# A change to a kernel

A Trainium2 kernel in raw Bass. Each change is traced through the code before it is run; then its result is given, and at the end why.

## The inputs

From the reference program:

~~~python
D_MODEL = 2048
BATCH = 1
SEQ = 256
DEPTH = 1
CHUNK = 64
Q_BLOCK = 128
N_MIXERS = 3
RMS_EPS = 1e-6
SB_HEADS = 16
SB_HEAD_DIM = D_MODEL // SB_HEADS
HG_HEADS = 16
HG_KEY_DIM = D_MODEL // HG_HEADS
HG_VAL_DIM = D_MODEL // HG_HEADS
HG_WIDTH = HG_HEADS * HG_KEY_DIM
MLA_HEADS = 16
MLA_NOPE = 128
MLA_ROPE = 64
MLA_V = 128
MLA_Q_RANK = 768
MLA_KV_RANK = 512
ROPE_THETA = 10000.0
D_FF = 4 * D_MODEL
N_META = 16
POOL_WIDTH = D_MODEL
POOL_WINDOWS = (2, 4, 8, 16)
N_POOL_GROUPS = len(POOL_WINDOWS)
POOL_GROUP = POOL_WIDTH // N_POOL_GROUPS
CONV_WIDTH = D_MODEL
CONV_K = 3
N_BRANCHES = 2
FFN_HIDDEN = ((8 * D_MODEL // 3 + 255) // 256) * 256
IN_PROJ_WIDTH = POOL_WIDTH + 3 * CONV_WIDTH + N_BRANCHES * D_MODEL
EPS = 1e-6
_drawn_inputs = setup_inputs
def setup_inputs(seed=0):
    out = dict(first_inputs(seed))
    for name, value in second_inputs(seed + 1).items():
        if name != "x":
            out[name + "_2"] = value
    return out
def setup_inputs(seed=0):
    import zlib
    import numpy as np
    out = dict(_drawn_inputs(seed))
    spreads = {}
    factors = {'norm_mix': 2.962,
     'norm_mix_g_2': 2.971,
     'b_gate_2': 8.0,
     'pool_scale_2': 31.704,
     'norm_ffn_g_2': 15.14,
     'norm_final_g_2': 7.751,
     'norm_mlp': 3.129}
    for name, (base, spread) in spreads.items():
        noise = np.random.default_rng([zlib.crc32(name.encode()), seed]).standard_normal(out[name].shape)
        drawn = base * np.exp(spread * noise) if base else spread * noise
        out[name] = __import__('jax').numpy.asarray(drawn.astype(out[name].dtype))
    for name, factor in factors.items():
        out[name] = (out[name] * factor).astype(out[name].dtype)
    return out
~~~

## The kernel

This version passes the check below. Parts that the changes do not touch are left out, as marked.

~~~python
from contextlib import ExitStack
import concourse.bass as bass
from concourse import mybir
ALU = mybir.AluOpType
ACT = mybir.ActivationFunctionType
F32 = mybir.dt.float32
F32R = mybir.dt.float32r
P = 128
D = 2048
NT = D // P
T = 256
MT = T // P
M = 16
TW = M + T
HD = 128
HEADS = D // HD
GH = 4
KT = 4
PW = 512
JT = PW // P
CH = D // (KT * P)
D_FF = 4 * D
FFN = 5632
WINDOWS = (2, 4, 8, 16)
EPS = 1e-6
QK_SCALE = HD ** -0.5
RAW = 4
UK = 2
UNITS = KT // UK
SPLIT = 4
AHEAD = SPLIT
KINDS = {
    "x": dict(full=1, act=2, pool=1),
    "q": dict(full=1, act=1, pool=1),
    "k": dict(full=1, act=1, pool=1),
    "v": dict(full=1, act=1, pool=1),
    "attn": dict(full=1, act=1, pool=1, mid=1),
    "res": dict(full=1, act=2, pool=1, mid=1, sq=1),
    "resb": dict(full=1, act=3, pool=1, mid=2, sq=1),
    "res2": dict(full=1, act=3, pool=1, mid=3, sq=3),
    "add": dict(full=1, act=1, mid=1),
    "relu2": dict(full=1, act=2, pool=1, mid=2),
    "u0": dict(full=1, pool=2, mid=2),
    "u1": dict(full=1, pool=2, mid=3),
    "u2": dict(full=1, pool=2, mid=4),
    "u3": dict(full=1, pool=2, mid=5),
    "ga": dict(full=1, act=2, mid=2, pool=1),
    "pw": dict(full=1, mid=1),
    "gc": dict(full=1),
    "vv": dict(full=1, pool=5, mid=1),
    "gb": dict(full=1, act=2, pool=1, mid=2),
    "gbr": dict(full=1, act=2, mid=2),
    "co": dict(full=1, act=2, pool=1, mid=2),
    "gate": dict(full=1, act=2, pool=1, mid=1),
    "up": dict(full=1, act=2, pool=1, mid=2),
    "fin": dict(full=1, act=2, mid=4),
}
PAIRED = ("add", "relu2", "res2", "resb", "ga", "gb", "gbr", "co", "gate", "up")
WIDE = dict([(f"u{g}", (M + 1 - w) // 2 * 2) for g, w in enumerate(WINDOWS)] + [("gc", M - 2), ("vv", M - 2)])
NORM_AT = (2, 3, 5, 6)
NORM_CHUNK = 2
NAMES = ("chunk", "full", "act", "pool", "mid", "sq")
class Panel:
    def __init__(self, kind, weight, row0, col, chunks=CH, tile0=0, src=None, needs=None):
        self.kind, self.weight, self.row0, self.col = kind, weight, row0, col
        self.chunks, self.tile0, self.src, self.needs = chunks, tile0, src, needs
class Stage:
    def __init__(self, name, iters, panels, index=None, norm=None, order=None, attn=None):
        self.name, self.iters, self.panels, self.norm = name, iters, panels, norm
        self.order = order or [(k, c) for k, p in enumerate(panels) for c in range(p.chunks)]
        self.attn = attn
        self.index = index or (lambda i, k: i * len(panels) + k)
def attn_steps(st, q):
    if st.attn is None:
        return []
    steps = [(g, st.attn + q - (8 * g + 4)) for g in range(HEADS // GH)]
    return [(g, s) for g, s in steps if 0 <= s <= 8]
def attn_over(st, q):
    return st.attn is None or st.attn + q - (8 * (HEADS // GH - 1) + 4) > 8
class Counts:
    def __init__(self):
        self.n = {k: 0 for k in NAMES}
        self.i, self.per = None, None
    def at(self, name, more=0):
        v = self.n[name] + more
        return v if self.i is None else self.i * self.per[name] + v
    def enter(self, stage, i):
        self.i = i
        self.start = dict(self.n)
        self.per = {k: 0 for k in NAMES}
        for p in stage.panels:
            self.per["chunk"] += p.chunks
            for k, v in KINDS[p.kind].items():
                self.per[k] += v
    def leave(self, stage):
        self.i = None
        for k in NAMES:
            assert self.n[k] == self.start[k] + self.per[k], (stage.name, k)
            self.n[k] = self.start[k] + stage.iters * self.per[k]
    def event(self, kind):
        for k, v in KINDS[kind].items():
            self.n[k] += v
def make_stages():
# ... lines 104 to 106 left out
    def add(name, iters, panels, makes=None, norm=None, index=None):
        assert norm is None or iters == 1
        stages.append(Stage(name, iters, panels, index, norm))
        made = []
        for i in range(iters):
            for p in panels:
                c.n["chunk"] += p.chunks
                c.event(p.kind)
                if makes and p.kind in makes:
                    made.append(c.n["pool"])
        ready[name] = made
        return made
    for _ in range(CH):
        c.event("x")
    ready["x"] = [c.n["pool"] - CH + 1 + j for j in range(CH)]
    add("q", 1, [Panel("q", "w_qkv", 0, lambda i, g=g: g * PW, src="A", needs="x") for g in range(4)], ("q",))
    kv = []
# ... lines 124 to 128 left out
    for kind in ("k", "v", "k", "attn", "v", "k", "attn", "v", "k", "attn", "v", "attn"):
        c.event(kind)
        if kind == "attn":
            o_ready.append(c.n["pool"])
    c.n["chunk"] += len(kv) * CH
    ready["kv"] = o_ready
    add("w_o", 1, [Panel("res", "w_o1", 0, lambda i, g=g: g * PW, src="B", needs="kv") for g in range(4)], ("res",))
    stages[-1].order = ([(0, 0), (0, 1), (0, 2), (1, 0), (1, 1), (1, 2), (0, 3), (1, 3)] +
                        [(k, ch) for k in (2, 3) for ch in range(CH)])
    stages[-1].attn = len(kv) * CH
    for f in range(D_FF // D):
        if f == 0:
# ... lines 141 to 150 left out
    def loop2(name, kind, weight, col0, src, needs=None, **kw):
        add(name, 2, [Panel(kind, weight, 0, lambda i, h=h: col0 + i * 2 * PW + h * PW, src=src, needs=needs)
                      for h in range(2)], (kind,), **kw)
    loop2("ga", "ga", "w_in", 4 * D, "A")
    add("pw", 1, [Panel("pw", "pool_w", g * PW, lambda i: 0, chunks=1, tile0=g * JT, src="B", needs="u")
                  for g in range(4)])
    loop2("gc", "gc", "w_in", 2 * D, "A")
# ... lines 158 to 162 left out
    def gate_up(name, d, n, j0=0, norm=None):
        return add(name, n, [Panel("gate", "w_gate_up", 0, lambda i: (d + i) * PW, src="B", needs="wo2"),
                             Panel("up", "w_gate_up", 0, lambda i: FFN + (d + i) * PW, src="B", needs="wo2")],
                   ("up",), norm=norm, index=lambda i, k: i + j0)
# ... lines 167 to 180 left out
def build(nc, x, meta, norm_mix, norm_mlp, final_norm, w_qkv, w_o1, w1, w2, norm_mix_2, w_in, b_gate,
          pool_w, pool_scale, conv_w, conv_out_w, w_o2, norm_ffn_2, w_gate_up, w_down, norm_final_2, out):
    stages, ready, n_chunks = make_stages()
    dram = dict(w_qkv=w_qkv[0], w_o1=w_o1[0], w1=w1[0], w2=w2[0], w_in=w_in,
                pool_w=pool_w.rearrange("g c n -> (g c) n"), conv_out_w=conv_out_w, w_o2=w_o2,
                w_gate_up=w_gate_up, w_down=w_down)
    with ExitStack() as ctx:
        top = [(nc.sbuf_base + 63) // 64 * 64]
        arena_bytes = 0
        def place(name, shape, dt=F32, at=None):
            size = 4
            for s in shape[1:]:
                size *= s
            size = (size + 31) // 32 * 32
            off = top[0] if at is None else at
            if at is None:
                top[0] += size
            return nc.alloc_sbuf_tensor_at(name, shape, dt, offset=off), off
        def sem(name):
            return ctx.enter_context(nc.semaphore(name))
# ... lines 201 to 207 left out
        full, _ = place("full", [P, JT, T])
# ... lines 209 to 222 left out
        region = top[0]
        za, _ = place("za", [P, NT, T])
        G, _ = place("G", [P, NT, TW])
        at = region
# ... lines 227 to 245 left out
        ctx.enter_context(nc.sbuf_tensor("arena", [P, arena_bytes // 4], F32))
        ps = ctx.enter_context(nc.psum_tensor("ps", [P, 8, 512], F32))
        V_MIX, V_MLP, V_FIN1, V_MIX2, V_FFN2, V_FIN2 = (NT * i for i in range(6))
        V_PS, V_BG, V_CV = 96, 96 + NT, 96 + 3 * NT
        raw_landed = [sem(f"raw_landed{s}") for s in range(RAW)]
        w_hi = sem("w_hi")
        w_lo = sem("w_lo")
        w_used = sem("w_used")
        full_ready = sem("full_ready")
        act_done = sem("act_done")
        pool_done = sem("pool_done")
        dve_mid = sem("dve_mid")
        sq_step = sem("sq_step")
        x_landed = [sem(f"x_landed{j}") for j in range(CH)]
        mix_landed = sem("mix_landed")
        vec_landed = sem("vec_landed")
# ... lines 262 to 271 left out
        vec_ready = sem("vec_ready")
        tr_done = sem("tr_done")
        meta_t = sem("meta_t")
        meta_step = sem("meta_step")
# ... lines 276 to 302 left out
        def cast(ap):
            return ap.bitcast(F32)
        def gain(v0, j):
            return vec[:, bass.ds(v0 + j * JT, JT)].unsqueeze(2).to_broadcast([P, JT, T])
        def rows(r, n):
            return r.unsqueeze(1).to_broadcast([P, JT, n])
        def tiles(buf, j, lo=0, n=T):
            return buf[:, bass.ds(j * JT, JT), lo:lo + n]
        def narrow(half):
            return ps[:, 4 * half:4 * half + 2, :].rearrange("p b (t n) -> p (b t) n", t=2)
        def paired(half, part):
            return ps[:, 4 * half:4 * half + 4, part * T:(part + 1) * T]
        def wide(half, lo):
            return ps[:, 4 * half:4 * half + 4, lo:TW]
        def x_bank(j):
            return ps[:, 2 + 4 * (j % 2):4 + 4 * (j % 2), :].rearrange("p b (t n) -> p (b t) n", t=2)
        def run(eng, counts, body):
            for st in stages:
                if st.iters == 1:
                    body(st, 0)
                else:
                    with eng.Fori(0, st.iters) as i:
                        counts.enter(st, i)
                        body(st, i)
                    counts.leave(st)
        @block.sync
        def _(sp):
            cnt = Counts()
            def load_x(j):
                cols = slice(j * PW, (j + 1) * PW)
                sp.dma_start(x_tok[:, :, cols], x[0, :, cols].rearrange("(m p) n -> p m n", p=P)
                             ).then_inc(x_landed[j], 16)
            def load_vectors():
                for v, r0 in ((norm_mix[0], V_MIX), (norm_mlp[0], V_MLP), (final_norm, V_FIN1), (norm_mix_2, V_MIX2), (norm_ffn_2, V_FFN2),
                              (norm_final_2, V_FIN2)):
                    sp.dma_start(gv[r0:r0 + NT, 0, :], v.rearrange("(t p) -> t p", p=P)).then_inc(vec_landed, 16)
                sp.dma_start(gv[0:NT, 1, :], pool_scale.rearrange("(t p) -> t p", p=P)).then_inc(vec_landed, 16)
                sp.dma_start(gv[NT:3 * NT, 1, :], b_gate.rearrange("(t p) -> t p", p=P)).then_inc(vec_landed, 16)
                sp.dma_start(gv[3 * NT:6 * NT, 1, :], conv_w.rearrange("k (t p) -> (k t) p", p=P)
                             ).then_inc(vec_landed, 16)
                sp.dma_start(meta_tok[:], meta).then_inc(meta_landed, 16)
            load_x(0)
            def body(st, i):
                for k, c in st.order:
                    p = st.panels[k]
                    src = dram[p.weight]
                    n = cnt.n["chunk"]
                    if 1 <= n < CH:
                        load_x(n)
                    if n == RAW:
                        load_vectors()
                    if st.iters > 1 or n >= RAW:
                        sp.wait_ge(w_lo, cnt.at("chunk", 1 - RAW) * UNITS)
                    r = p.row0 + c * KT * P
                    sp.dma_start(raw[:, n % RAW],
                                 src[r:r + KT * P, bass.ds(p.col(i), PW)].rearrange("(t p) n -> p t n", p=P)
                                 ).then_inc(raw_landed[n % RAW], 16)
                    cnt.n["chunk"] += 1
            def loops():
                for st in stages:
                    if st.iters == 1:
                        body(st, 0)
                    else:
                        with sp.Fori(0, st.iters) as i:
                            cnt.i = i
                            start = cnt.n["chunk"]
                            cnt.per = {"chunk": sum(p.chunks for p in st.panels)}
                            body(st, i)
                        cnt.i = None
                        cnt.n["chunk"] = start + st.iters * cnt.per["chunk"]
# ... lines 373 to 379 left out
        def unit_of(n, u):
            return (n * UNITS + u) % SPLIT
        def landed_count(cnt, ahead):
            n = cnt.n["chunk"] + ahead
            base = 16 * (n // RAW + 1)
            if cnt.i is None:
                return base
            assert cnt.per["chunk"] % RAW == 0
            return cnt.i * (16 * cnt.per["chunk"] // RAW) + base
        @block.scalar
        def _(act):
            cnt = Counts()
            act.dma_start(gm[:], norm_mix[0].rearrange("(t p) -> t p", p=P)).then_inc(mix_landed, 16)
            def split_hi(ahead=AHEAD // UNITS):
                n = cnt.n["chunk"] + ahead
                if n >= n_chunks:
                    return
                act.wait_ge(raw_landed[n % RAW], landed_count(cnt, ahead))
                for u in range(UNITS):
                    if cnt.i is not None or n * UNITS + u >= SPLIT:
                        act.wait_ge(w_used, cnt.at("chunk", ahead) * UNITS + (u + 1 - SPLIT))
                    act.activation(whi[:, unit_of(n, u)], raw[:, n % RAW, u * UK:(u + 1) * UK, :],
                                   ACT.Copy).then_inc(w_hi, 1)
            def operand(j):
                act.wait_ge(tr_done, j + 1)
                act.activation(tiles(h, j), x_bank(j), ACT.Copy).then_inc(act_done, 1)
                act.wait_ge(full_ready, cnt.at("full", 1))
                act.activation(tiles(a_hi, j, M), full[:], ACT.Copy).then_inc(act_done, 1)
                cnt.event("x")
            def token_squares(m):
                act.activation(x_sq[:, m, :], x_tok[:, m, :], ACT.Square,
                               accum_out=stat[:, m:m + 1]).then_inc(ssq_ready, 1)
            def cross_out(kind, half):
                if kind in PAIRED:
                    act.wait_ge(w_used, cnt.at("chunk") * UNITS)
                    act.wait_ge(full_ready, cnt.at("full"))
                    act.wait_ge(pool_done, cnt.at("pool"))
                    act.activation(full[:], paired(half, 1), ACT.Copy).then_inc(act_done, 1)
            def evac(kind, j):
                dst = {"q": tiles(b_hi, j), "k": k_hi[:], "v": v_hi[:], "res": tiles(a_hi, j, M),
                       "res2": tiles(a_hi, j, M), "up": tiles(a_hi, j, M), "relu2": tiles(b_hi, j), "co": tiles(a_hi, j, M), "resb": tiles(b_hi, j),
                       "gb": tiles(b_hi, j), "attn": tiles(b_hi, j)}
                if kind == "fin":
                    act.wait_ge(y_t, j + 1)
                    act.activation(o_tok[:, :, j * PW:(j + 1) * PW], ps[:, 2:4, :], ACT.Copy).then_inc(act_done, 1)
                    return
                if not KINDS[kind].get("act") or kind == "add":
                    return
                act.wait_ge(full_ready, cnt.at("full", 1))
                if kind == "ga":
                    act.activation(tiles(za, j), full[:], ACT.Sigmoid).then_inc(act_done, 1)
                elif kind == "gbr":
                    act.activation(tiles(G, j), full[:], ACT.Sigmoid).then_inc(act_done, 1)
                elif kind == "gate":
                    act.activation(S1[:, :, 0:T], U[:, :, 0:T], ACT.Sigmoid).then_inc(act_done, 1)
                else:
                    src = full[:].rearrange("p a b -> p (a b)").rearrange("p (a b) -> p a b", b=PW) if kind == "v" else full[:]
                    act.activation(dst[kind], src, ACT.Copy).then_inc(act_done, 1)
                if kind in ("res", "resb", "res2"):
                    act.wait_ge(sq_step, cnt.at("sq"))
                    act.activation(sqt, tiles(h, j), ACT.Square).then_inc(act_done, 1)
            def root(k):
                act.wait_ge(ms_ready, NORM_AT[k])
                act.activation(ms[:, 1, M:TW], ms[:, 0, M:TW], ACT.Sqrt).then_inc(root_ready, 1)
                if k == 1:
                    act.wait_ge(ms_ready, NORM_AT[k] + 1)
                    act.activation(ms[:, 1, :], ms[:, 0, :], ACT.Sqrt).then_inc(root_ready, 1)
            def weights_exp(g):
                act.wait_ge(arg_ready, g + 1)
                for b, hd in ((2, 0), (6, 2)):
                    last = act.activation(t1[:, hd:hd + 2, :], ps[:, b:b + 2, 0:3 * P], ACT.Exp)
                last.then_inc(a_exp, 1)
            def weights_hi(g):
                act.wait_ge(a_full, g + 1)
                act.activation(p_hi[:], t1[:], ACT.Copy).then_inc(aw_hi, 1)
            def softplus_ln(g):
                act.wait_ge(z_read, g + 1)
                act.activation(t1[:], t1[:], ACT.Exp).then_inc(act_chain, 1)
                act.wait_ge(act_chain, g + 1)
                act.activation(t1[:], t1[:], ACT.Ln, bias=1.0).then_inc(sp_ln, 1)
            def softplus_hi(g):
                act.wait_ge(sp_full, g + 1)
                act.activation(p_hi[:], t2[:], ACT.Copy).then_inc(sp_hi, 1)
            operand(0)
            split_hi(0)
            operand(1)
            split_hi(1)
            split_early = [False]
            def body(st, i):
                for q, (k, c) in enumerate(st.order):
                    p = st.panels[k]
                    if not split_early[0]:
                        split_hi()
                    split_early[0] = False
                    cnt.n["chunk"] += 1
                    if st.name == "q" and k == 0:
                        if c < 2:
                            operand(c + 2)
                        if c == 2:
                            for m in range(MT):
                                token_squares(m)
                            act.wait_ge(ms_ready, 1)
                            act.activation(stat[:, 4:6], stat[:, 2:4], ACT.Sqrt).then_inc(root_ready, 1)
                    if st.name == "q" and k == 1 and c == 2:
                        act.wait_ge(meta_step, 2)
                        act.activation(a_hi[:, :, 0:M], S1[:, 0, 0:NT * M].rearrange("p (t n) -> p t n", n=M),
                                       ACT.Copy).then_inc(meta_hi, 1)
                    if st.norm is not None and k == 0 and c == NORM_CHUNK:
                        root(st.norm)
                    if st.name == "dn_2" and k == 3 and c == 0:
                        act.activation(ms[:, 1, 0:2], ms[:, 0, 0:2], ACT.Sqrt)
                    for g, step in attn_steps(st, q):
                        if step == 7:
                            weights_hi(g)
                    if c == p.chunks - 1:
                        cross_out(p.kind, k % 2)
                        if p.kind == "fin":
                            act.wait_ge(dve_mid, cnt.at("mid", 1))
                            act.activation(sqt, tiles(h, k), ACT.Square).then_inc(act_done, 1)
                        if attn_over(st, q):
                            split_hi()
                            split_early[0] = True
                        evac(p.kind, k // 2 if p.kind in ("k", "v") else st.index(i, k))
                        cnt.event(p.kind)
                    for g, step in attn_steps(st, q):
                        if step == 2:
                            softplus_ln(g)
                        if step == 4:
                            softplus_hi(g)
                        if step == 6:
                            weights_exp(g)
                        if step == 8:
                            evac("attn", g)
                            cnt.event("attn")
# ... lines 514 to 516 left out
            act.wait_ge(col_ready, 1)
            act.wait_ge(act_done, cnt.at("act"))
            for half in range(2):
                cols = slice(half * (D // 2), (half + 1) * (D // 2))
                act.activation(o_tok[:, 1, cols], o_tok[:, 1, cols], ACT.Copy,
                               scale=stat[:, 1:2]).then_inc(scaled_act, 1)
        @block.vector
        def _(dve):
            cnt = Counts()
            mid = [0]
            def step(ins):
                mid[0] += 1
                ins.then_inc(dve_mid, 1)
                dve.wait_ge(dve_mid, cnt.at("mid", mid[0]))
            def split_lo(ahead=AHEAD // UNITS):
                n = cnt.n["chunk"] + ahead
                if n >= n_chunks:
                    return
                dve.wait_ge(raw_landed[n % RAW], landed_count(cnt, ahead))
                for u in range(UNITS):
                    dve.wait_ge(w_hi, cnt.at("chunk", ahead) * UNITS + (u + 1))
                    s = unit_of(n, u)
                    dve.tensor_tensor(wlo[:, s], raw[:, n % RAW, u * UK:(u + 1) * UK, :], cast(whi[:, s]),
                                      ALU.subtract).then_inc(w_lo, 1)
            dve.memset(ones[:], 1.0)
            dve.memset(acc[:], 0.0).then_inc(consts, 1)
            dve.wait_ge(vec_t, 1)
            dve.tensor_copy(vec[:, 0:NT], ps[:, 5, 0:NT]).then_inc(vec_ready, 1)
            dve.wait_ge(vec_ready, 1)
            def operand(j):
                dve.wait_ge(act_done, cnt.at("act", 1))
                if j > 0:
                    dve.wait_ge(pool_done, cnt.at("pool"))
                dve.tensor_tensor(full[:], tiles(h, j), gain(V_MIX, j), ALU.mult).then_inc(full_ready, 1)
                cnt.event("x")
            operand(0)
            split_lo(0)
            operand(1)
            split_lo(1)
            def vectors():
                dve.wait_ge(vec_t, 2)
                dve.tensor_copy(vec[:], ps[:, 7, T:T + 192]).then_inc(vec_ready, 1)
                dve.wait_ge(vec_ready, 2)
            def token_rms():
                dve.wait_ge(ssq_ready, 2)
                dve.tensor_scalar(stat[:, 2:4], stat[:, 0:2], 1.0 / D, EPS, ALU.mult, ALU.add).then_inc(ms_ready, 1)
                dve.wait_ge(root_ready, 1)
                dve.reciprocal(stat[:, 6:8], stat[:, 4:6]).then_inc(rstd_ready, 1)
                dve.wait_ge(rstd_ready, 1)
                for m in range(MT):
                    last = dve.tensor_scalar(S2[:, m, 0:P], ident[:], stat[:, 6 + m:7 + m], None, ALU.mult)
                last.then_inc(diag_ready, 1)
            def token_rows():
                dve.wait_ge(rr_mm, 1)
                dve.tensor_copy(rr[:, M:TW], ps[:, 7, 0:T]).then_inc(diag_ready, 1)
                dve.wait_ge(diag_ready, 2)
            def meta_operand():
# ... lines 574 to 601 left out
            def softplus_sum(g):
                dve.wait_ge(sp_ln, g + 1)
                dve.tensor_tensor(t2[:], t2[:], t1[:], ALU.add).then_inc(sp_raw, 1)
            def softplus_lo(g):
                dve.wait_ge(sp_hi, g + 1)
                dve.tensor_tensor(p_lo[:], t2[:], cast(p_hi[:]), ALU.subtract).then_inc(sp_lo, 1)
            def weights_lo(g):
                dve.wait_ge(aw_hi, g + 1)
                dve.tensor_tensor(p_lo[:], t1[:], cast(p_hi[:]), ALU.subtract).then_inc(aw_lo, 1)
            def attn_out(g):
                mid[0] = 0
                dve.wait_ge(o_ready, g + 1)
                dve.wait_ge(pool_done, cnt.at("pool"))
                dve.tensor_copy(full[:, 0:2, :], ps[:, 2:4, 0:T]).then_inc(dve_mid, 1)
                dve.tensor_copy(full[:, 2:4, :], ps[:, 6:8, 0:T]).then_inc(full_ready, 1)
                cnt.event("attn")
            def norm(k):
# ... lines 619 to 637 left out
            def evac(kind, half, j):
                mid[0] = 0
                dve.wait_ge(w_used, cnt.at("chunk") * UNITS)
                dve.wait_ge(full_ready, cnt.at("full"))
                dve.wait_ge(act_done, cnt.at("act", 1 if kind in PAIRED else 0))
                dve.wait_ge(pool_done, cnt.at("pool"))
                n = paired(half, 0) if kind in PAIRED else narrow(half)
                r = rows(rr[:, M:TW], T)
                if kind in PAIRED and kind not in ("add", "gate", "res2"):
                    step(dve.tensor_tensor(full[:], n, full[:], ALU.add))
                if kind == "q":
                    last = dve.scalar_tensor_tensor(out=full[:], in0=n, scalar=QK_SCALE, in1=r,
# ... lines 650 to 656 left out
                elif kind == "add":
                    step(dve.tensor_tensor(tiles(h, j), tiles(h, j), n, ALU.add))
                    last = dve.tensor_tensor(tiles(h, j), tiles(h, j), full[:], ALU.add)
                elif kind in ("res", "resb"):
                    step(dve.tensor_tensor(tiles(h, j), tiles(h, j), n if kind == "res" else full[:], ALU.add))
                    last = dve.tensor_tensor(full[:], tiles(h, j), gain(V_MLP if kind == "res" else V_FFN2, j), ALU.mult)
                elif kind == "res2":
                    dve.wait_ge(sq_step, cnt.at("sq"))
                    step(dve.tensor_tensor(U[:, :, 0:T], full[:], n, ALU.add))
                    step(dve.tensor_tensor(U[:, :, 0:T], tiles(h, j), U[:, :, 0:T], ALU.add))
                    step(dve.tensor_tensor(tiles(h, j), U[:, :, 0:T], gain(V_FIN1, j), ALU.mult))
                    last = dve.tensor_tensor(full[:], tiles(h, j), gain(V_MIX2, j), ALU.mult)
                elif kind == "relu2":
                    step(dve.tensor_tensor(full[:], full[:], r, ALU.mult))
                    last = dve.scalar_tensor_tensor(out=full[:], in0=full[:], scalar=0.0, in1=full[:],
                                                    op0=ALU.max, op1=ALU.mult)
                elif kind in ("u0", "u1", "u2", "u3"):
                    lo = WIDE[kind]
                    step(dve.tensor_tensor(U[:, :, lo:TW], wide(half, lo), rows(rr[:, lo:TW], TW - lo), ALU.mult))
                    src, bufs, w = U, [S1, S2], 1
                    while w < WINDOWS[j]:
                        lo += w
                        dst = bufs[0]
                        step(dve.tensor_tensor(dst[:, :, lo:TW], src[:, :, lo:TW], src[:, :, lo - w:TW - w], ALU.add))
                        src, bufs, w = dst, bufs[::-1], 2 * w
                    last = dve.scalar_tensor_tensor(out=full[:], in0=src[:, :, M:TW], scalar=1.0 / w,
                                                    in1=U[:, :, M:TW], op0=ALU.mult, op1=ALU.subtract)
                elif kind in ("ga", "gbr"):
                    step(dve.tensor_tensor(full[:], full[:], r, ALU.mult))
                    last = dve.tensor_tensor(full[:], full[:], gain(V_BG if kind == "ga" else V_BG + NT, j), ALU.add)
                elif kind == "pw":
                    step(dve.tensor_tensor(full[:], n, gain(V_PS, j), ALU.mult))
                    last = dve.tensor_tensor(tiles(za, j), tiles(za, j), full[:], ALU.mult)
                elif kind == "gc":
                    lo = WIDE[kind]
                    last = dve.tensor_tensor(tiles(G, j, lo, TW - lo), wide(half, lo), rows(rr[:, lo:TW], TW - lo),
                                             ALU.mult)
                elif kind == "vv":
                    lo = WIDE[kind]
                    step(dve.tensor_tensor(U[:, :, lo:TW], wide(half, lo), rows(rr[:, lo:TW], TW - lo), ALU.mult))
                    last = dve.tensor_tensor(U[:, :, lo:TW], U[:, :, lo:TW], tiles(G, j, lo, TW - lo), ALU.mult)
                elif kind == "gb":
                    step(dve.tensor_tensor(full[:], full[:], r, ALU.mult))
                    last = dve.tensor_tensor(full[:], full[:], tiles(G, j), ALU.mult)
                elif kind == "co":
                    step(dve.tensor_tensor(full[:], full[:], tiles(G, j), ALU.mult))
                    last = dve.tensor_tensor(full[:], full[:], tiles(za, j), ALU.add)
                elif kind == "gate":
                    step(dve.tensor_tensor(U[:, :, 0:T], n, full[:], ALU.add))
                    last = dve.tensor_tensor(U[:, :, 0:T], U[:, :, 0:T], r, ALU.mult)
                elif kind == "up":
                    step(dve.tensor_tensor(full[:], full[:], r, ALU.mult))
                    last = dve.tensor_tensor(full[:], full[:], S1[:, :, 0:T], ALU.mult)
                elif kind == "fin":
                    step(dve.tensor_tensor(tiles(h, j), tiles(h, j), n, ALU.add))
                    if j > 0:
                        dve.wait_ge(y_t, j)
                    last = dve.tensor_tensor(full[:], tiles(h, j), gain(V_FIN2, j), ALU.mult)
                last.then_inc(full_ready, 1)
                if kind == "fin":
                    dve.wait_ge(act_done, cnt.at("act", 1))
                    dve.wait_ge(tri_ready, 8)
                    step(dve.tensor_tensor(acc[:, 1:3, :], S2[:, 0:2, 0:T], S2[:, 2:4, 0:T], ALU.add))
                    step(dve.tensor_tensor(acc[:, 0, :], acc[:, 0, :], acc[:, 1, :], ALU.add))
                    step(dve.tensor_tensor(acc[:, 0, :], acc[:, 0, :], acc[:, 2, :], ALU.add))
            def body(st, i):
                for q, (k, c) in enumerate(st.order):
                    p = st.panels[k]
                    for g, s in attn_steps(st, q):
                        if s == 5:
                            softplus_lo(g)
                    split_lo()
                    cnt.n["chunk"] += 1
                    if st.name == "q" and k == 0:
                        if c < 2:
                            operand(c + 2)
                        if c == 2:
                            token_rms()
                        if c == 3:
                            token_rows()
                    if st.name == "q" and k == 1 and c == 2:
                        vectors()
                        meta_operand()
                    if st.norm is not None and k == 0 and c == NORM_CHUNK:
                        norm(st.norm)
                    if c == p.chunks - 1:
                        evac(p.kind, k % 2, k // 2 if p.kind in ("k", "v") else st.index(i, k))
                        cnt.event(p.kind)
                    for g, s in attn_steps(st, q):
                        if s == 1:
                            z_out(g)
                        if s == 3:
                            softplus_sum(g)
                        if s == 7:
                            weights_lo(g)
                        if s == 8:
                            attn_out(g)
# ... lines 754 to 758 left out
            dve.reciprocal(stat[:, 0:2], stat[:, 4:6]).then_inc(col_ready, 1)
            dve.wait_ge(col_ready, 1)
            dve.wait_ge(act_done, cnt.at("act"))
            for half in range(2):
                cols = slice(half * (D // 2), (half + 1) * (D // 2))
                dve.tensor_scalar(o_tok[:, 0, cols], o_tok[:, 0, cols], stat[:, 0:1], None,
                                  ALU.mult).then_inc(scaled_dve, 1)
        @block.gpsimd
        def _(pool):
            cnt = Counts()
            pool.memset(ident[:], 0.0).then_inc(tri_ready, 1)
            pool.wait_ge(tri_ready, 1)
            pool.affine_select(out=ident[:], in_=ident[:], compare_op=ALU.not_equal, fill=1.0, base=0,
                               pattern=[[-1, P]], channel_multiplier=1).then_inc(consts, 1)
            pool.memset(tri32[:], -1.0).then_inc(tri_ready, 1)
            pool.wait_ge(tri_ready, 2)
            pool.tensor_copy(negone[:], tri32[:]).then_inc(tri_ready, 1)
            pool.wait_ge(tri_ready, 3)
            pool.affine_select(out=tri32[:], in_=tri32[:], compare_op=ALU.is_ge, fill=0.0, base=0,
                               pattern=[[-1, P]], channel_multiplier=1).then_inc(tri_ready, 1)
            pool.wait_ge(tri_ready, 4)
            pool.tensor_copy(negtri[:], tri32[:]).then_inc(tri_ready, 1)
            for j in range(CH):
                pool.wait_ge(act_done, cnt.at("act", 2))
                pool.tensor_tensor(tiles(a_lo, j, M), full[:], cast(tiles(a_hi, j, M)),
                                   ALU.subtract).then_inc(pool_done, 1)
                cnt.event("x")
            def lo_part(kind, j):
                to_b = ("q", "relu2", "gb", "attn", "resb", "u0", "u1", "u2", "u3")
                if kind == "k":
                    lo, hi, src = k_lo[:], k_hi[:], full[:]
                elif kind == "v":
                    lo, hi = v_lo[:], v_hi[:]
                    src = full[:].rearrange("p a b -> p (a b)").rearrange("p (a b) -> p a b", b=PW)
                elif kind in to_b:
                    lo, hi, src = tiles(b_lo, j), tiles(b_hi, j), full[:]
                else:
                    lo, hi, src = tiles(a_lo, j, M), tiles(a_hi, j, M), full[:]
                if kind in ("u0", "u1", "u2", "u3"):
                    pool.wait_ge(full_ready, cnt.at("full", 1))
                    pool.tensor_copy(hi, src).then_inc(pool_done, 1)
                    pool.wait_ge(pool_done, cnt.at("pool", 1))
                else:
                    pool.wait_ge(act_done, cnt.at("act", 2 if kind in PAIRED else 1))
                pool.tensor_tensor(lo, src, cast(hi), ALU.subtract).then_inc(pool_done, 1)
            def add_squares(dst, sq, n):
                pool.wait_ge(act_done, cnt.at("act", n))
                pool.tensor_tensor(dst, dst, sq, ALU.add).then_inc(sq_step, 1)
            def conv(j):
                y, t = S1[:, :, 0:T], S2[:, :, 0:T]
                pool.wait_ge(full_ready, cnt.at("full", 1))
                for tap in range(3):
                    dst = y if tap == 0 else t
                    pool.tensor_tensor(dst, U[:, :, M - 2 + tap:TW - 2 + tap], gain(V_CV + tap * NT, j),
                                       ALU.mult).then_inc(pool_done, 1)
                    pool.wait_ge(pool_done, cnt.at("pool", 2 * tap if tap else 1))
                    if tap > 0:
                        pool.tensor_tensor(tiles(G, j) if tap == 2 else y, y, t, ALU.add).then_inc(pool_done, 1)
                        pool.wait_ge(pool_done, cnt.at("pool", 2 * tap + 1))
            def mask(t, before, after, g):
                pool.wait_ge(before, g + 1)
                for hd in range(GH):
                    v = t[:, hd, :].rearrange("p (b n) -> p b n", n=P)[:, 0:3:2, :]
                    last = pool.affine_select(out=v, in_=v, compare_op=ALU.is_gt, fill=0.0, base=0,
                                              pattern=[[0, 2], [1, P]], channel_multiplier=-1)
                last.then_inc(after, 1)
            def evac(kind, j):
                if kind == "ga":
                    pool.wait_ge(rstd_ready, 3)
                    pool.tensor_tensor(tiles(h, j), tiles(h, j), rows(rr1[:], T), ALU.mult).then_inc(pool_done, 1)
                elif kind == "gate":
                    pool.wait_ge(act_done, cnt.at("act", 2))
                    pool.tensor_tensor(S1[:, :, 0:T], S1[:, :, 0:T], U[:, :, 0:T], ALU.mult).then_inc(pool_done, 1)
                elif kind == "vv":
                    conv(j)
                elif KINDS[kind].get("pool"):
                    if kind == "res2":
                        pool.wait_ge(full_ready, cnt.at("full", 1))
                        pool.tensor_tensor(U[:, :, 0:T], U[:, :, 0:T], U[:, :, 0:T], ALU.mult).then_inc(sq_step, 1)
                    else:
                        lo_part(kind, j)
                if kind in ("res", "resb"):
                    add_squares(acc[:], sqt, 2 if kind == "res" else 3)
                if kind == "res2":
                    pool.wait_ge(sq_step, cnt.at("sq", 1))
                    pool.tensor_tensor(acc[:], acc[:], U[:, :, 0:T], ALU.add).then_inc(sq_step, 1)
                    add_squares(acc2, sqt, 3)
                    lo_part(kind, j)
            def body(st, i):
                for q, (k, c) in enumerate(st.order):
                    p = st.panels[k]
                    cnt.n["chunk"] += 1
                    if c == p.chunks - 1:
                        evac(p.kind, k // 2 if p.kind in ("k", "v") else st.index(i, k))
                        cnt.event(p.kind)
                    for g, s in attn_steps(st, q):
                        if s == 4:
                            mask(t2, sp_raw, sp_full, g)
                        if s == 6:
                            mask(t1, a_exp, a_full, g)
                        if s == 8:
                            lo_part("attn", g)
                            cnt.event("attn")
            def fresh_sums(norms):
                pool.wait_ge(norm_mm, norms)
                if norms == 1:
                    pool.memset(acc2, 0.0)
                pool.memset(acc[:], 0.0).then_inc(tri_ready, 1)
                pool.wait_ge(tri_ready, 5 + norms)
            pool.wait_ge(consts, 2)
            for st in stages:
                if st.name in ("w2_3", "wo2", "dn_2"):
                    fresh_sums({"w2_3": 1, "wo2": 2, "dn_2": 3}[st.name])
                if st.iters == 1:
                    body(st, 0)
                else:
                    with pool.Fori(0, st.iters) as i:
                        cnt.enter(st, i)
                        body(st, i)
                    cnt.leave(st)
        @block.tensor
        def _(pe):
            cnt = Counts()
            pe.wait_ge(consts, 2)
            def operand(j):
                pe.wait_ge(x_landed[j], 16)
                if j >= 2:
                    pe.wait_ge(act_done, KINDS["x"]["act"] * (j - 2) + 1)
                for t in range(JT):
                    for m in range(MT):
                        last = pe.transpose(x_bank(j)[:, t, m * P:(m + 1) * P],
                                            x_tok[:, m, (j * JT + t) * P:(j * JT + t + 1) * P], ident[:])
                last.then_inc(tr_done, 1)
                cnt.event("x")
            pe.wait_ge(mix_landed, 16)
            pe.transpose(ps[:, 5, 0:NT], gm[:], ident[0:NT, 0:NT]).then_inc(vec_t, 1)
            operand(0)
            operand(1)
            def vectors():
                pe.wait_ge(vec_landed, 16 * 9)
                pe.wait_ge(diag_ready, 2)
                for b in range(2):
                    last = pe.transpose(ps[:, 7, T + 96 * b:T + 96 * b + 96], gv[:, b, :], ident[0:96, 0:96])
                last.then_inc(vec_t, 1)
            def meta_turn():
                pe.wait_ge(meta_landed, 16)
                pe.wait_ge(act_done, KINDS["x"]["act"] * 3 + 1)
                for t in range(NT):
                    last = pe.transpose(ps[:, 6, T + t * M:T + (t + 1) * M], meta_tok[:, t * P:(t + 1) * P],
                                        ident[0:M, 0:M])
                last.then_inc(meta_t, 1)
            def token_rows():
                pe.wait_ge(diag_ready, 1)
                for m in range(MT):
                    last = pe.matmul(ps[:, 7, m * P:(m + 1) * P], ones[:], S2[:, m, 0:P], start=(m == 0),
                                     stop=(m == MT - 1), skip_group_check=True)
                last.then_inc(rr_mm, 1)
            bufs = {"A": (a_buf, M), "B": (b_buf, 0)}
            def three(out, w_h, w_l, x_h, x_l, start, stop):
                pe.matmul(out, w_h, x_h, start=start, stop=False, skip_group_check=True)
                pe.matmul(out, w_h, x_l, start=False, stop=False, skip_group_check=True)
                return pe.matmul(out, w_l, x_h, start=False, stop=stop, skip_group_check=True)
            def chunk(p, c, half):
                n = cnt.n["chunk"]
                if p.needs:
                    pe.wait_ge(pool_done, ready[p.needs][c if p.chunks > 1 else p.tile0 // JT])
                buf, off = bufs[p.src]
                hi, lo = buf[:, 0], buf[:, 1]
                for u in range(UNITS):
                    s = unit_of(n, u)
# ... lines 929 to 960 left out
            def scores(g):
                pe.wait_ge(pool_done, cnt.at("pool", -1 if g > 0 else 0))
                if g > 0:
                    pe.wait_ge(full_ready, cnt.at("full"))
                for hd in range(GH):
                    t = g * GH + hd
                    three(ps[:, hb[hd], 0:T], k_hi[:, hd, 0:P], k_lo[:, hd, 0:P], b_hi[:, t, :], b_lo[:, t, :],
                          True, False)
                    last = three(ps[:, hb[hd], T:T + P], k_hi[:, hd, P:T], k_lo[:, hd, P:T],
                                 b_hi[:, t, P:T], b_lo[:, t, P:T], False, False)
                last.then_inc(z_ready, 1)
            def suffix_sums(g):
                pe.wait_ge(sp_lo, g + 1)
                pe.wait_ge(tri_ready, 5)
                for hd in range(GH):
                    for part in (p_hi, p_lo):
                        pe.matmul(ps[:, hb[hd], 0:T], negtri[:], part[:, hd, 0:T], start=False, stop=False,
                                  skip_group_check=True)
                        pe.matmul(ps[:, hb[hd], P:T], negone[:], part[:, hd, T:T + P], start=False, stop=False,
                                  skip_group_check=True)
                        last = pe.matmul(ps[:, hb[hd], T:T + P], negtri[:], part[:, hd, T:T + P], start=False,
                                         stop=part is p_lo, skip_group_check=True)
                last.then_inc(arg_ready, 1)
            def values(g):
                pe.wait_ge(aw_lo, g + 1)
                for hd in range(GH):
                    col = slice(hd * HD, (hd + 1) * HD)
                    three(ps[:, hb[hd], 0:T], v_hi[:, 0, col], v_lo[:, 0, col], p_hi[:, hd, 0:T], p_lo[:, hd, 0:T],
                          True, False)
                    last = three(ps[:, hb[hd], P:T], v_hi[:, 1, col], v_lo[:, 1, col], p_hi[:, hd, T:T + P],
                                 p_lo[:, hd, T:T + P], False, True)
                last.then_inc(o_ready, 1)
# ... lines 993 to 1004 left out
            def turn(j):
                pe.wait_ge(full_ready, cnt.at("full"))
                pe.wait_ge(act_done, cnt.at("act", -2))
                for m in range(MT):
                    for t in range(JT):
                        last = pe.transpose(ps[:, 2 + m, t * P:(t + 1) * P], full[:, t, m * P:(m + 1) * P], ident[:])
                last.then_inc(y_t, 1)
            def token_sums():
                pe.wait_ge(dve_mid, cnt.at("mid"))
                for m in range(MT):
                    last = pe.matmul(ps[:, 7, 2 * m:2 * m + 2], acc[:, 0, m * P:(m + 1) * P], ones[:, 0:2],
                                     start=(m == 0), stop=True, skip_group_check=True)
                last.then_inc(y_sums, 1)
            def banks_free(st, k):
                back = -1
                if st.name == "q" and k < 2:
                    return
                if st.name == "kv" and k >= 2 and k % 2 == 0 or st.name == "w_o" and k == 0:
                    back = -2
                if st.name == "w_o" and k == 1:
                    back = 0
                pe.wait_ge(full_ready, cnt.at("full", back))
            def body(st, i):
                for q, (k, c) in enumerate(st.order):
                    p = st.panels[k]
                    if c == 0:
                        banks_free(st, k)
                        if st.name == "q" and k == 1:
                            pe.wait_ge(vec_ready, 1)
                        if st.name == "u" and k == 0:
                            pe.wait_ge(meta_step, 5)
                        if st.norm == 1 and k == 1:
                            pe.wait_ge(norm_mid, 3)
                        elif st.norm is not None and k == 1:
                            pe.wait_ge(ms_ready, NORM_AT[st.norm])
                    chunk(p, c, k % 2)
                    if st.name == "q" and k == 0:
                        if c < 2:
                            operand(c + 2)
                        if c == 3:
                            token_rows()
                    if st.name == "q" and k == 1 and c == 1:
                        vectors()
                        meta_turn()
                    if c == 0 and st.name == "dn_2" and k > 0:
                        turn(k - 1)
                    if st.norm is not None and k == 0 and c == NORM_CHUNK:
                        norm(st.norm)
                    if c == p.chunks - 1:
                        cnt.event(p.kind)
                    for g, s in attn_steps(st, q):
                        if s == 1:
                            scores(g)
                        if s == 6:
                            suffix_sums(g)
                        if s == 8:
                            values(g)
                            cnt.event("attn")
# ... lines 1063 to 1065 left out
_INS = ["x", "meta_tokens_2", "norm_mix", "norm_mlp", "final_norm", "sb_w_qkv", "sb_w_o", "mlp_w1", "mlp_w2",
        "norm_mix_g_2", "w_in_2", "b_gate_2", "pool_w_2", "pool_scale_2", "conv_w_2", "conv_out_w_2", "w_o_2",
        "norm_ffn_g_2", "w_gate_up_2", "w_down_2", "norm_final_g_2"]
def kernel(**inputs):
# ... lines 1070 to 1074 left out
    for name in _INS:
        a = np.ascontiguousarray(inputs[name])
        arrays[f"in_{name}_dram"] = a
        args.append(nc.dram_tensor(f"in_{name}_dram", a.shape, mybir.dt.from_np(a.dtype), kind="ExternalInput").ap())
    out = nc.dram_tensor("out_dram", (1, T, D), F32, kind="ExternalOutput").ap()
# ... lines 1080 to 1083 left out
~~~

## The check

Each version is built for the chip and then run in the instruction-level simulator with its race detector on. The run must end, and the outputs must be finite and agree with the reference within bounds. A version can fail by a data race, a semaphore race, a deadlock, NaN or inf, wrong values, a read of memory that it has not written, or a refusal by the build. The simulator fills memory that was never written with NaN and refuses most reads of bytes that still belong to an earlier tile. The race detector takes semaphore waits and drains, with what follows from them, as order. Queue order serves between TensorE's matmuls and transposes, except in the row-tile case below; on another engine it does not order a compute instruction's write after an earlier compute instruction's read, whatever the distance. It also counts as data races, when nothing orders them, two engines on one PSUM bank and 32-partition quadrant, reads included; two matmuls from different row tiles of one tiling mode into one bank and quadrant; and two Pool instructions in which different Q7 cores both read or both write the same 16 partitions, the cores being counted from each operand's start partition. A wait on an engine's compute instruction covers its earlier compute instructions. Most reads of SBUF or PSUM bytes last written under another tensor's name are refused, padding included.

## Change 1, to the kernel above

~~~diff
--- before.py
+++ after.py
@@ -44,8 +44,8 @@
     "u1": dict(full=1, pool=2, mid=3),
     "u2": dict(full=1, pool=2, mid=4),
     "u3": dict(full=1, pool=2, mid=5),
-    "ga": dict(full=1, act=2, mid=2, pool=1),
-    "pw": dict(full=1, mid=1),
+    "ga": dict(full=1, act=2, mid=2, pool=2),
+    "pw": dict(full=1),
     "gc": dict(full=1),
     "vv": dict(full=1, pool=5, mid=1),
     "gb": dict(full=1, act=2, pool=1, mid=2),
@@ -400,12 +400,12 @@
                         act.wait_ge(w_used, cnt.at("chunk", ahead) * UNITS + (u + 1 - SPLIT))
                     act.activation(whi[:, unit_of(n, u)], raw[:, n % RAW, u * UK:(u + 1) * UK, :],
                                    ACT.Copy).then_inc(w_hi, 1)
-            def operand(j):
-                act.wait_ge(tr_done, j + 1)
-                act.activation(tiles(h, j), x_bank(j), ACT.Copy).then_inc(act_done, 1)
+            def operand_hi(j):
                 act.wait_ge(full_ready, cnt.at("full", 1))
                 act.activation(tiles(a_hi, j, M), full[:], ACT.Copy).then_inc(act_done, 1)
                 cnt.event("x")
+            def tokens_out(j):
+                act.activation(tiles(h, j), x_bank(j), ACT.Copy).then_inc(act_done, 1)
             def token_squares(m):
                 act.activation(x_sq[:, m, :], x_tok[:, m, :], ACT.Square,
                                accum_out=stat[:, m:m + 1]).then_inc(ssq_ready, 1)
@@ -460,10 +460,12 @@
             def softplus_hi(g):
                 act.wait_ge(sp_full, g + 1)
                 act.activation(p_hi[:], t2[:], ACT.Copy).then_inc(sp_hi, 1)
-            operand(0)
+            operand_hi(0)
             split_hi(0)
-            operand(1)
+            tokens_out(0)
+            operand_hi(1)
             split_hi(1)
+            tokens_out(1)
             split_early = [False]
             def body(st, i):
                 for q, (k, c) in enumerate(st.order):
@@ -474,7 +476,8 @@
                     cnt.n["chunk"] += 1
                     if st.name == "q" and k == 0:
                         if c < 2:
-                            operand(c + 2)
+                            operand_hi(c + 2)
+                            tokens_out(c + 2)
                         if c == 2:
                             for m in range(MT):
                                 token_squares(m)
@@ -544,10 +547,10 @@
             dve.tensor_copy(vec[:, 0:NT], ps[:, 5, 0:NT]).then_inc(vec_ready, 1)
             dve.wait_ge(vec_ready, 1)
             def operand(j):
-                dve.wait_ge(act_done, cnt.at("act", 1))
+                dve.wait_ge(tr_done, j + 1)
                 if j > 0:
                     dve.wait_ge(pool_done, cnt.at("pool"))
-                dve.tensor_tensor(full[:], tiles(h, j), gain(V_MIX, j), ALU.mult).then_inc(full_ready, 1)
+                dve.tensor_tensor(full[:], x_bank(j), gain(V_MIX, j), ALU.mult).then_inc(full_ready, 1)
                 cnt.event("x")
             operand(0)
             split_lo(0)
@@ -685,8 +688,7 @@
                     step(dve.tensor_tensor(full[:], full[:], r, ALU.mult))
                     last = dve.tensor_tensor(full[:], full[:], gain(V_BG if kind == "ga" else V_BG + NT, j), ALU.add)
                 elif kind == "pw":
-                    step(dve.tensor_tensor(full[:], n, gain(V_PS, j), ALU.mult))
-                    last = dve.tensor_tensor(tiles(za, j), tiles(za, j), full[:], ALU.mult)
+                    last = dve.tensor_tensor(tiles(za, j), tiles(za, j), n, ALU.mult)
                 elif kind == "gc":
                     lo = WIDE[kind]
                     last = dve.tensor_tensor(tiles(G, j, lo, TW - lo), wide(half, lo), rows(rr[:, lo:TW], TW - lo),
@@ -779,7 +781,7 @@
             pool.wait_ge(tri_ready, 4)
             pool.tensor_copy(negtri[:], tri32[:]).then_inc(tri_ready, 1)
             for j in range(CH):
-                pool.wait_ge(act_done, cnt.at("act", 2))
+                pool.wait_ge(act_done, cnt.at("act", 1))
                 pool.tensor_tensor(tiles(a_lo, j, M), full[:], cast(tiles(a_hi, j, M)),
                                    ALU.subtract).then_inc(pool_done, 1)
                 cnt.event("x")
@@ -826,6 +828,8 @@
                 if kind == "ga":
                     pool.wait_ge(rstd_ready, 3)
                     pool.tensor_tensor(tiles(h, j), tiles(h, j), rows(rr1[:], T), ALU.mult).then_inc(pool_done, 1)
+                    pool.wait_ge(act_done, cnt.at("act", 2))
+                    pool.tensor_tensor(tiles(za, j), tiles(za, j), gain(V_PS, j), ALU.mult).then_inc(pool_done, 1)
                 elif kind == "gate":
                     pool.wait_ge(act_done, cnt.at("act", 2))
                     pool.tensor_tensor(S1[:, :, 0:T], S1[:, :, 0:T], U[:, :, 0:T], ALU.mult).then_inc(pool_done, 1)
@@ -883,7 +887,7 @@
             def operand(j):
                 pe.wait_ge(x_landed[j], 16)
                 if j >= 2:
-                    pe.wait_ge(act_done, KINDS["x"]["act"] * (j - 2) + 1)
+                    pe.wait_ge(act_done, KINDS["x"]["act"] * (j - 1))
                 for t in range(JT):
                     for m in range(MT):
                         last = pe.transpose(x_bank(j)[:, t, m * P:(m + 1) * P],
@@ -902,7 +906,7 @@
                 last.then_inc(vec_t, 1)
             def meta_turn():
                 pe.wait_ge(meta_landed, 16)
-                pe.wait_ge(act_done, KINDS["x"]["act"] * 3 + 1)
+                pe.wait_ge(act_done, KINDS["x"]["act"] * CH)
                 for t in range(NT):
                     last = pe.transpose(ps[:, 6, T + t * M:T + (t + 1) * M], meta_tok[:, t * P:(t + 1) * P],
                                         ident[0:M, 0:M])
~~~

### Trace

1. Hunks in order.
 - KINDS: `ga` goes from pool=1 to pool=2; `pw` loses mid=1.
 - ACT `operand` is split into `operand_hi` (full to a_hi) and `tokens_out` (x_bank to h); the wait on `tr_done` goes.
 - ACT prologue and body: `tokens_out(j)` now follows `operand_hi(j)`, with `split_hi` between them for j=0,1.
 - DVE `operand`: waits `tr_done` instead of `act_done`, and reads `x_bank(j)` in PSUM instead of h.
 - DVE `pw`: one multiply of za by n; `full` is no longer written.
 - Pool x loop: waits `act_done` +1 instead of +2.
 - Pool `ga`: an added wait `cnt.at("act", 2)` and an added in-place multiply of za by gain V_PS.
 - PE `operand` and `meta_turn`: new `act_done` values, 2*(j-1) and 8.

2. Numbering of `act_done` in the x phase. ACT increments are now operand_hi(0)=1, tokens_out(0)=2, operand_hi(1)=3, tokens_out(1)=4, operand_hi(2)=5, tokens_out(2)=6, operand_hi(3)=7, tokens_out(3)=8. `cnt.event("x")` runs inside `operand_hi`, before its tokens_out, but the only count used in between is chunk (in `split_hi`) and full (in `operand_hi`). The total stays 8, as KINDS x act=2 says.

3. Can ACT read x_bank(j) before the transposes land? `tokens_out` has no wait of its own. `operand_hi(j)` just before it waits `full_ready` j+1, and DVE raised that after `dve.wait_ge(tr_done, j + 1)`. ACT waits at its queue head, so tokens_out(j) follows the transposes.

4. Do ACT and DVE meet in a bank? x_bank(0) and x_bank(2) are banks 2,3; x_bank(1) and x_bank(3) are banks 6,7. tokens_out(j) follows DVE's read of the same banks through full_ready. While ACT copies banks 2,3 for j=0, DVE may read banks 6,7 for j=1. DVE operand(2) in banks 2,3 needs tr_done 3, and PE operand(2) waits `act_done` 2*(2-1)=2, which is tokens_out(0). Operand(3) waits 4, which is tokens_out(1). The Trainium skill counts collisions by bank and quadrant, and no pair shares one here.

5. Bank 6 and 7 reuse. `meta_turn` writes bank 6 columns T and up after act_done 8 = tokens_out(3); the old value 7 would now be operand_hi(3), so the new constant is needed and right. `token_rows` writes bank 7 after diag_ready 1. DVE raises that after `ssq_ready` 2, whose ACT instructions come after tokens_out(3) at c==1 (squares at c==2). A wait on an engine's compute instruction covers its earlier compute instructions, so the copy of bank 7 is over. `vectors` waits diag_ready 2, later still.

6. The removed DVE wait: who now protects `full`? Operand(1) writes full after `pool_done` 1. Its readers were ACT operand_hi(0) and Pool's subtract. Pool's subtract waited act_done 0+1=1 = operand_hi(0), so pool_done 1 carries both. For j=3 the values are pool_done 3 and act 2*2+1=5 = operand_hi(2). The first q evacuation waits act 8 and pool 4. A write to full before a reader ends is excluded.

7. Pool's x wait. For j=0..3 it asks 1, 3, 5, 7, each exactly operand_hi(j), the writer of a_hi tile group j. The full it reads is ordered by that same instruction's full_ready wait.

8. Deadlock by hand.
 - PE: transposes 0 and 1, chunk 0, operand(2), chunk 1, operand(3).
 - ACT: hi(0), split 0, tok(0), hi(1), split 1, tok(1), split 2, hi(2), tok(2), split 3, hi(3), tok(3).
 - DVE: op(0), lo 0, op(1), lo 1, lo 2, op(2), lo 3, op(3).
 - split_hi(2) needs w_used 1, from PE chunk 0, which needs pool_done 1 and the splits of chunk 0, all earlier.
 - PE operand(2) needs act 2, issued by ACT before split 2. hi(2) needs DVE op(2), which needs that transpose and pool_done 2, and pool_done 2 needs act 3. Operand(3) needs act 4, before split 2. The graph moves forward and no cycle appears.

9. New operands on DVE. `x_bank(j)` is [P,4,256] over two adjacent banks, formed like `narrow`, which DVE already reads. The second input is vec in SBUF, so there is one PSUM tensor input. vec[:, 0:16] is ready, since DVE waits vec_ready 1 above. Later h readers: the q evacuation on DVE waits act 8, so its successors see h complete. fp32 values copied through h or read directly are the same.

10. Pool `ga`. Index j is i*2+k inside `Fori`, and `gain(V_PS, j)` uses `bass.ds`. `cnt.at("act", 2)` counts cross_out (+1) and the Sigmoid into za (+2), so the read of za follows its writer under the same name. All three operands are SBUF. vec beyond NT was written by DVE before the DVE full_ready that ACT waited for in this panel, and act_done carries that to Pool. Columns 96..111 hold pool_scale, from gv[0:NT, 1, :]. The preceding Pool instruction writes h, not za, and operands all use the same partition start, so no two Q7 cores mix partitions.

11. Does the larger pool count agree? Pool does two increments per ga panel: h, then za. `enter` builds per-iteration pool 4 for two panels, 8 for the stage; `leave` checks it. `ready` lists come from `c.event`, so they shift too. DVE and ACT waiting for `cnt.at("pool")` at the next panel now also wait for the za multiply of the previous panel, which waits an ACT Sigmoid already earlier in ACT's queue. That does not turn into a cycle.

12. `pw` on DVE. `last = dve.tensor_tensor(tiles(za, j), tiles(za, j), n, ALU.mult)` has one PSUM input, as `add` has. za from Pool is ordered by `dve.wait_ge(pool_done, cnt.at("pool"))`. The single instruction both reads the bank and raises full_ready, so `banks_free` remains sound. No `step` runs, matching mid 0, and a missing mid key is harmless since `enter` and `event` iterate items. Value: (sigmoid*scale)*n against sigmoid*(n*scale), a rounding difference only.

13. Was the pw write to `full` a link that a later write needs? The next writers are later cross_outs on ACT, whose earlier reader of full was ACT's own ga Sigmoid, and ACT queue order would not order that. The cross_out waits `full_ready` including pw, and DVE's pw evacuation waited act_done at the ga total. The link survives. `co` reads za after DVE waits full_ready past pw.

14. Left out in part: make_stages, chunk, meta_operand, norm, z_out. The buffer map is also unprinted, so aliasing of h and za with other names rests on unchanged first writers: h's and za's are still ACT.

15. Weighing. No fault follows from the printed lines. The riskiest access is ACT's copy of x_bank beside DVE's new PSUM read and PE's overwrite; it closes by `act.wait_ge(full_ready, cnt.at("full", 1))` and `KINDS["x"]["act"] * (j - 1)`. The forecast is a pass.

Verdict before the run: it passes the check (chance of passing: 92 in 100).

### Result

The version passed the check.

## Why change 1 passed

A near version failed with a data race:

~~~text
PsumBankConflict: PSUM bank conflict (core 0): Activation READ(ps) and the earlier DVE READ(ps) both use PSUM bank 2, partitions 0-31, and nothing orders them: the earlier instruction is DVE instruction #4 and engine Activation is only synchronized with DVE instructions through #2.
Prior Instruction I-5769 : DVE TensorTensor wait:S[tr_done]>=1 out=[dt.float32@full_55_set:[[1024, 128], [1, 1024]]] in=[dt.float32@ps_set+1024:[[4096, 128], [1, 1024]], dt.float32@vec_64_set:[[192, 128], [1, 4], [0, 256]]] op=AluOpType.mult  update:S[full_ready]++1
[cut]
~~~

From that version to this one:

~~~diff
--- before.py
+++ after.py
@@ -401,10 +401,10 @@
                     act.activation(whi[:, unit_of(n, u)], raw[:, n % RAW, u * UK:(u + 1) * UK, :],
                                    ACT.Copy).then_inc(w_hi, 1)
-            def operand(j):
-                act.wait_ge(tr_done, j + 1)
-                act.activation(tiles(h, j), x_bank(j), ACT.Copy).then_inc(act_done, 1)
+            def operand_hi(j):
                 act.wait_ge(full_ready, cnt.at("full", 1))
                 act.activation(tiles(a_hi, j, M), full[:], ACT.Copy).then_inc(act_done, 1)
                 cnt.event("x")
+            def tokens_out(j):
+                act.activation(tiles(h, j), x_bank(j), ACT.Copy).then_inc(act_done, 1)
             def token_squares(m):
                 act.activation(x_sq[:, m, :], x_tok[:, m, :], ACT.Square,
@@ -461,8 +461,10 @@
                 act.wait_ge(sp_full, g + 1)
                 act.activation(p_hi[:], t2[:], ACT.Copy).then_inc(sp_hi, 1)
-            operand(0)
+            operand_hi(0)
             split_hi(0)
-            operand(1)
+            tokens_out(0)
+            operand_hi(1)
             split_hi(1)
+            tokens_out(1)
             split_early = [False]
             def body(st, i):
@@ -475,5 +477,6 @@
                     if st.name == "q" and k == 0:
                         if c < 2:
-                            operand(c + 2)
+                            operand_hi(c + 2)
+                            tokens_out(c + 2)
                         if c == 2:
                             for m in range(MT):
@@ -779,5 +782,5 @@
             pool.tensor_copy(negtri[:], tri32[:]).then_inc(tri_ready, 1)
             for j in range(CH):
-                pool.wait_ge(act_done, cnt.at("act", 2))
+                pool.wait_ge(act_done, cnt.at("act", 1))
                 pool.tensor_tensor(tiles(a_lo, j, M), full[:], cast(tiles(a_hi, j, M)),
                                    ALU.subtract).then_inc(pool_done, 1)
~~~

The easiest place to break is the PSUM pair `x_bank(j)`. DVE now reads it for `full`, ACT still copies it into h, and PE refills banks 2,3 and 6,7 for j=2 and 3.

`operand_hi(j)` holds `act.wait_ge(full_ready, cnt.at("full", 1))`, that is j+1, which DVE raises on the multiply that reads `x_bank(j)`. `tokens_out(j)` sits behind that wait on ACT's queue, so ACT's read follows DVE's. PE refills after `act_done` 2*(j-1): 2 for j=2, 4 for j=3, each the matching `tokens_out`.

In the near version ACT's `operand` waits only `tr_done` and copies at once, while DVE's multiply waits on the same `tr_done`. The message shows this: I-5769 waits `S[tr_done]>=1` and reads `ps_set+1024`, which at 512 floats a bank is bank 2. ACT is synchronized with DVE only through #2, while that read is #4. The ACT instruction is likely the h copy, since the printed part does not name it.

The message supplies the rule that unordered reads by two engines conflict. The PSUM page agrees: a ScalarE read against a VectorE read on one bank and quadrant raised `PSUM_COLLISION`, and colliding readers mostly got wrong data. The near version was not run on a chip.

The trace in hindsight. The forecast was right. Step 4 decided it: "tokens_out(j) follows DVE's read of the same banks through full_ready", resting on step 3's queue argument. This is exactly the order the near version lacks.

One claim of step 5 is too strong: the new constant in `meta_turn` is right, but not needed. PE has already waited `diag_ready` 1 in `token_rows` and 2 in `vectors`, and DVE raises the first after `ssq_ready` 2, whose ACT instructions come after tokens_out(3). So with the old value 7 the copy of bank 6 would also be over. Recounted: `act_done` runs 1 to 8, Pool waits 1, 3, 5, 7, PE waits 2, 4 and 8, `split_hi(2)` waits `w_used` 1 and then 2, and `ga` raises pool by 8 over its stage.

Step 8 rests on left-out lines of `chunk`, step 11 on `make_stages`, and step 13 on the unprinted order of stages after `pw`. Step 14 admits an unprinted buffer map. The pass settles these for the simulator only.

To carry over. When a second engine is given a direct PSUM read that another engine also makes, check that a semaphore orders the two reads of that bank and quadrant. A shared wait on the producer leaves them free to collide.
